# A change to a kernel

A Trainium2 kernel in Tile for eight cores. Each change is traced through the code before it is run; then its result is given, and at the end why.

## The inputs

From the reference program:

~~~python
D_MODEL = 1024
BATCH = 1
SEQ = 256
DEPTH = 2
N_Q_HEADS = 8
N_KV_HEADS = 2
GQA_GROUP = N_Q_HEADS // N_KV_HEADS
HEAD_DIM = 64
WINDOW = 128
WIN_BLOCK = 128
ROPE_THETA = 10000.0
MASK_VALUE = -1e30
HGRN_HEADS = 4
HGRN_KEY_DIM = 128
HGRN_VAL_DIM = 128
HGRN_CHUNK = 16
LOGF_MIN = -4.0
LB_FLOOR = 1e-30
N_GROUPS = 4
EXPERTS_PER_GROUP = 8
N_EXPERTS = N_GROUPS * EXPERTS_PER_GROUP
TOP_K = 2
D_EXPERT = 512
MOE_BLOCK = 128
NORM_EPS = 1e-6
ATTN_Q_W = N_Q_HEADS * HEAD_DIM
ATTN_KV_W = N_KV_HEADS * HEAD_DIM
HGRN_F_W = HGRN_HEADS * HGRN_KEY_DIM
HGRN_V_W = HGRN_HEADS * HGRN_VAL_DIM
SPLIT_SIZES = (ATTN_Q_W, ATTN_KV_W, ATTN_KV_W,
               HGRN_F_W, HGRN_F_W, HGRN_F_W, HGRN_V_W, HGRN_V_W,
               D_MODEL, D_MODEL)
IN_WIDTH = sum(SPLIT_SIZES)
kernel_name = "hybrid_swa_hgrn2_hmoe_encoder"
_drawn_inputs = setup_float32
def setup_float32(seed: int = 0) -> dict:
    key = jax.random.key(0)
    ks = jax.random.split(key, 18)
    f32 = jnp.float32
    nrm = lambda k, shape, scale: jax.random.normal(k, shape, f32) * scale
    return {
        "x": nrm(ks[0], (BATCH, SEQ, D_MODEL), 1.0),
        "attn_norm_g": 1.0 + nrm(ks[1], (DEPTH, D_MODEL), 0.02),
        "w_in": nrm(ks[2], (DEPTH, D_MODEL, IN_WIDTH), D_MODEL ** -0.5),
        "sink_logits": nrm(ks[3], (DEPTH, N_Q_HEADS), 0.5),
        "hgrn_lb_table": nrm(ks[4], (DEPTH, 2, HGRN_F_W), 0.5),
        "hgrn_norm_g": 1.0 + nrm(ks[5], (DEPTH, HGRN_V_W), 0.02),
        "w_up_attn": nrm(ks[6], (DEPTH, ATTN_Q_W, D_MODEL), ATTN_Q_W ** -0.5),
        "w_up_hgrn": nrm(ks[7], (DEPTH, HGRN_V_W, D_MODEL), HGRN_V_W ** -0.5),
        "w_out": nrm(ks[8], (DEPTH, D_MODEL, D_MODEL), D_MODEL ** -0.5),
        "ffn_norm_g": 1.0 + nrm(ks[9], (DEPTH, D_MODEL), 0.02),
        "w_router_group": nrm(ks[10], (DEPTH, D_MODEL, N_GROUPS), D_MODEL ** -0.5),
        "b_router_group": nrm(ks[11], (DEPTH, N_GROUPS), 0.01),
        "w_router_expert": nrm(ks[12], (DEPTH, N_GROUPS, D_MODEL, EXPERTS_PER_GROUP), D_MODEL ** -0.5),
        "b_router_expert": nrm(ks[13], (DEPTH, N_GROUPS, EXPERTS_PER_GROUP), 0.01),
        "w_expert_gate": nrm(ks[14], (DEPTH, N_EXPERTS, D_MODEL, D_EXPERT), D_MODEL ** -0.5),
        "w_expert_up": nrm(ks[15], (DEPTH, N_EXPERTS, D_MODEL, D_EXPERT), D_MODEL ** -0.5),
        "w_expert_down": nrm(ks[16], (DEPTH, N_EXPERTS, D_EXPERT, D_MODEL), D_EXPERT ** -0.5),
        "final_norm_g": 1.0 + nrm(ks[17], (D_MODEL,), 0.02),
    }
def setup_float32(seed=0):
    import zlib
    import numpy as np
    out = dict(_drawn_inputs(seed))
    spreads = {}
    factors = {'sink_logits': 8.0,
     'hgrn_norm_g': 3.063,
     'b_router_expert': 4.183,
     'final_norm_g': 8.206,
     'b_router_group': 2.853}
    for name, (base, spread) in spreads.items():
        noise = np.random.default_rng([zlib.crc32(name.encode()), seed]).standard_normal(out[name].shape)
        drawn = base * np.exp(spread * noise) if base else spread * noise
        out[name] = __import__('jax').numpy.asarray(drawn.astype(out[name].dtype))
    for name, factor in factors.items():
        out[name] = (out[name] * factor).astype(out[name].dtype)
    return out
def setup_inputs():
    return {k: jnp.asarray(v).astype(jnp.bfloat16) for k, v in setup_float32(0).items()}
~~~

## The kernel

This version passes the check below. Parts that the changes do not touch are left out, as marked.

~~~python
import contextlib
import numpy as np
from concourse import bass, mybir
AF = mybir.ActivationFunctionType
OP = mybir.AluOpType
AX = mybir.AxisListType
BF = mybir.dt.bfloat16
F32 = mybir.dt.float32
HF = mybir.dt.float16
U16 = mybir.dt.uint16
ALL = ("core_a", "core_b", "hbm")
GROUPS = [list(range(8))]
DEPTH = 2
CAP = 32
EPS = 1e-6
NEG = -1e30
def input_shard_spec():
    return {
        "sink_logits": (None, ALL),
        "hgrn_lb_table": (None, None, ("core_a", "core_b")),
        "hgrn_norm_g": (None, ALL),
        "w_up_attn": (None, None, ALL),
        "w_up_hgrn": (None, None, ALL),
        "w_out": (None, ALL, None),
        "w_expert_gate": (None, ALL, None, None),
        "w_expert_up": (None, ALL, None, None),
        "w_expert_down": (None, ALL, None, None),
    }
# ... lines 29 to 63 left out
def kernel(tc, ins, outs):
    nc = tc.nc
    V, S, PE, GP, SY = nc.vector, nc.scalar, nc.tensor, nc.gpsimd, nc.sync
# ... lines 67 to 69 left out
    with contextlib.ExitStack() as st:
        one = st.enter_context(tc.sbuf_pool(name="one", bufs=1))
        wpool = st.enter_context(tc.sbuf_pool(name="wexp", bufs=15))
        psum = st.enter_context(tc.psum_pool(name="psum", bufs=7))
        hot = st.enter_context(tc.psum_pool(name="hot", bufs=1))
        phase = [one]
        def T(shape, dt, name):
            return one.tile(list(shape), dt, name=name)
        def L(shape, dt, name):
            return phase[0].tile(list(shape), dt, name=name)
        def PS(dt=F32):
            return psum.tile([128, 512 if dt == F32 else 1024], dt, name="ps")
        def sync_dep(later, earlier):
            tc.add_manual_dep(
                later.ins,
                earlier.ins.name,
                mybir.DependencyInfo(mybir.DependencyClass.Sync, mybir.DependencyReason.DATA),
                reason="order",
            )
        hot_ps = hot.tile([128, 512], F32, name="hot")
        def warm(n, after=None):
            for _ in range(n):
                m = PE.matmul(hot_ps[:, :], cst[:, 0:128], cst[:, 0:512], start=True, stop=True)
                if after is not None:
                    sync_dep(m, after)
        chain = []
        def wdma(o, i, depth=4):
            d = SY.dma_start(out=o, in_=i)
            if len(chain) >= depth:
                tc.add_manual_dep(
                    d.ins,
                    chain[-depth].ins.name,
                    mybir.DependencyInfo(mybir.DependencyClass.Sync, mybir.DependencyReason.DATA),
                    reason="short weight queue",
                )
            chain.append(d)
# ... lines 106 to 113 left out
        def C(name):
            o, n = coff[name]
            return cst[:, o : o + n]
# ... lines 117 to 124 left out
        win, wup, wout, wr, we, rw = [], [], [], [], {}, []
# ... lines 126 to 150 left out
        def load_router(l):
            rg = T([128, 4, 2, 4], BF, "wrg")
            re = T([128, 4, 4, 2, 8], BF, "wre")
            wdma(
                rg[:].rearrange("p g c f -> p g (c f)"),
                ins["w_router_group"][l].rearrange("(g p c) f -> p g (c f)", g=4, c=2),
            )
            wdma(
                re[:].rearrange("p e g c f -> p (e g) (c f)"),
                ins["w_router_expert"][l].rearrange("e (g p c) f -> p (e g) (c f)", g=4, c=2),
            )
            rw.append((rg, re))
        def prep_router(l, after):
            rg, re = rw[l]
            rf = T([128, 4, 2, 36], F32, "wrf")
            sync_dep(S.copy(rf[:, :, :, 0:4], rg[:]), after)
            o = rf[:, :, :, 4:36].rearrange("p g c (e f) -> p (g c) e f", e=4)
            for e in range(4):
                sync_dep(S.copy(o[:, :, e, :], re[:, e].rearrange("p g c f -> p (g c) f")), after)
            wr.append(rf)
        def load_experts(l, kinds):
            for k in kinds:
                row = [wpool.tile([128, 4, 1024] if k == "down" else [128, 8, 512], BF, name="we") for _ in range(4)]
                we[l, k] = row
                n = row[0].shape[1] // 4
                pieces = [(e, h) for e in range(4) for h in range(4)]
                if k == "down":
                    pieces = [(e, h) for h in range(4) for e in range(4)]
                for e, h in pieces:
                    src = ins["w_expert_" + k][l, e].rearrange("(k p) f -> p k f", p=128)
                    wdma(row[e][:, n * h : n * h + n, :], src[:, n * h : n * h + n, :])
                    if extras:
                        SY.dma_start(out=extras[0][0], in_=extras.pop(0)[1])
# ... lines 184 to 203 left out
        def rstd(src, n, cols, name, scale):
            v = L([n, cols], F32, name + "v")
            V.tensor_scalar(v[:], src, scale, EPS, OP.mult, OP.add)
            r = L([n, cols], F32, name + "r")
            last_pow[0] = GP.tensor_tensor(r[:], v[:], mhalf[0:n, 0:cols], OP.pow)
            return r
        junk = L([128, 8, 260], HF, "mya")[:].rearrange("p a b -> p (a b)")
        junk0, junk1 = junk[:, 0:1024], junk[:, 1024:2048]
        ss0 = L([128, 2], F32, "ss0")
        S.activation(junk0, xf[:, 0, :], AF.Square, accum_out=ss0[:, 0:1])
        V.scalar_tensor_tensor(junk1, xf[:, 1, :], 1.0, xf[:, 1, :], OP.mult, OP.mult, accum_out=ss0[:, 1:2])
        V.tensor_copy(identb[:], C("ident"))
        smallT = PS(BF)
        PE.transpose(smallT[:, 0:16], small[0:16, :], identb[0:16, 0:16])
# ... lines 218 to 220 left out
        xn0 = L([128, 2, 1024], HF, "yrecv")
        warm(9)
        V.tensor_scalar(xn0[:, 0, :], xf[:, 0, :], r0[:, 0:1], None, OP.mult)
        V.tensor_scalar(xn0[:, 1, :], xf[:, 1, :], r0[:, 1:2], None, OP.mult)
        hT0 = L([128, 8, 256], HF, "mhT")
        for k4 in range(2):
            tp = PS(HF)
            for kk_ in range(4):
                k = 4 * k4 + kk_
                for a in range(2):
                    PE.transpose(
                        tp[:, 256 * kk_ + 128 * a : 256 * kk_ + 128 * a + 128],
                        xn0[:, a, 128 * k : 128 * k + 128],
                        C("ident"),
                    )
            for kk_ in range(4):
                k = 4 * k4 + kk_
                if k % 2:
                    S.activation(hT0[:, k, :], tp[:, 256 * kk_ : 256 * kk_ + 256], AF.Copy, scale=sc[:, k : k + 1])
                else:
                    V.tensor_scalar(hT0[:, k, :], tp[:, 256 * kk_ : 256 * kk_ + 256], sc[:, k : k + 1], None, OP.mult)
        identf = T([128, 128], F32, "identf")
        sync_dep(GP.tensor_copy(identf[:], C("ident")), last_pow[0])
        samef = T([128, 128], F32, "samef")
        sync_dep(GP.tensor_copy(samef[:], C("same_tok")), last_pow[0])
        GP.tensor_scalar(ltm[:], C("ge"), -1.0, 1.0, OP.mult, OP.add)
        for a, n_ in enumerate(("ge", "le")):
            GP.tensor_scalar(bias_win[:, 128 * a : 128 * a + 128], C(n_), 1e30, -1e30, OP.mult, OP.add)
        ones1 = T([128, 1], F32, "ones1")
        GP.memset(ones1[:], 1.0)
        onesb = T([128, 128], HF, "onesb")
        GP.memset(onesb[:], 1.0)
        lbm = T([128, 2], F32, "lbm")
        V.tensor_tensor(lbm[:], sc[:, 8:10], sc[:, 10:12], OP.max)
# ... lines 255 to 258 left out
        lbs = T([128, 2], F32, "lbs")
        V.tensor_tensor(lbs[:], lbe[:, 0:2], lbe[:, 2:4], OP.add)
        V.reciprocal(lbs[:], lbs[:])
        lb = T([128, 2, 2], F32, "lb")
# ... lines 263 to 265 left out
        fc = T([128, 4], F32, "fc")
        V.tensor_scalar(fc[:], lbv, -0.5, 0.5, OP.mult, OP.add)
        fa = T([128, 4], F32, "fa")
        V.tensor_scalar(fa[:], lbv, 1e-30, None, OP.max)
        V.tensor_tensor(fa[:], fa[:], fc[:], OP.add)
        e4 = float(np.exp(-4.0))
        fmin = T([128, 4], F32, "fmin")
        fci = T([128, 4], F32, "fci")
        V.tensor_scalar(fci[:], fc[:], 1e-30, None, OP.max)
        V.reciprocal(fci[:], fci[:])
        V.tensor_scalar(fmin[:], fa[:], -1.0, e4, OP.mult, OP.add)
        V.tensor_tensor(fmin[:], fmin[:], fci[:], OP.mult)
        ka = T([128, 4], F32, "ka")
        V.tensor_scalar(ka[:], fa[:], -0.5, 0.5, OP.mult, OP.add)
        kc = T([128, 4], F32, "kc")
        V.tensor_scalar(kc[:], fc[:], -0.5, None, OP.mult)
# ... lines 282 to 284 left out
        for d in range(2):
            for a in range(2):
                GP.memset(kp[d][a][:], 0.0)
        at = [T([128, 2, 128], HF, "at%d" % d) for d in range(2)]
        for d in range(2):
            GP.memset(at[d][:], 0.0)
        xs = T([128, 2, 257], F32, "xs")
        GP.memset(xs[:, :, 0:1], 0.0)
        sinkf = T([128, 2], F32, "sinkf")
        gvec = T([128, 4, 256], BF, "gvec")
        gc = T([128, 2, 2, 4], F32, "gc")
        brf = T([32, 2, 36], F32, "brf")
        xr = T([128, 256], F32, "xr0")
        def late_constants(after):
            sync_dep(V.tensor_copy(xr[:], xb[:]), after)
            sync_dep(V.tensor_copy(brf[:], brow[:]), after)
            ps = PS()
            for l in range(2):
                for c in range(2):
                    o = 8 * l + 4 * c
                    PE.matmul(ps[:, o : o + 4], rows[:, 1 + l, c:256:2], identb[0:4, 0:4], start=True, stop=True)
            sync_dep(V.tensor_copy(gc[:].rearrange("p l c g -> p (l c g)"), ps[:, 0:16]), after)
            for i in range(4):
                ps = PS()
                PE.matmul(ps[:, 0:256], C("grp")[0:4, :], rows[:, i, :], start=True, stop=True)
                sync_dep(S.copy(gvec[:, i, :], ps[:, 0:256]), after)
        def norm_stat(x, name, hot_n=0):
            junk = L([128, 256], F32, "junk")
            ss = L([128, 1], F32, name + "ss")
            S.activation(junk[:], x[:], AF.Square, accum_out=ss[:])
            ps = PS()
            warm(hot_n, PE.matmul(ps[:, 0:1], samef[:], ss[:], start=True, stop=True))
            return rstd(ps[:, 0:1], 128, 1, name, 1.0 / 1024)
        def gather(dst, sends):
            with tc.collective(replica_groups=GROUPS, shared_outs=[dst], sems=1) as cc:
                (sem,) = cc.sems
                inc = 0
                for o, i, kw in sends:
                    inc += cc.remote_dma_broadcast_einops(o, i, remote_sem=sem, **kw)
                cc.wait_inc(sem, inc, acquire=[dst])
        def reduce_tokens(make, x_old, name, overflow=None):
            ys = L([128, 2, 1024], HF, "ysend")
            yr = L([128, 2, 1024], HF, "yrecv")
            for a in range(2):
                for h in range(2):
                    o = ys[:, a, 512 * h : 512 * h + 512]
                    if h == 0:
                        sent = S.copy(o, make(a, h))
                    else:
                        V.tensor_copy(o, make(a, h))
            if overflow is None:
                warm(11, sent)
            else:
                overflow(ys)
            gather(yr[:], [(yr[:], ys[:], dict(rearrange="R (S p) a f -> S (R p) a f"))])
            acc = PS()
            for a in range(2):
                for g in range(4):
                    PE.matmul(
                        acc[32 * g : 32 * g + 32, 0:256],
                        C("sum%d" % a),
                        yr[:, a, 256 * g : 256 * g + 256],
                        start=(a == 0),
                        stop=(a == 1),
                        tile_position=(0, 32 * g),
                    )
            xn = T([128, 256], F32, name)
            sent = V.tensor_tensor(xn[:], acc[:, 0:256], x_old[:], OP.add)
            return xn
        def mixer(l, xr):
            tag = "m"
            w = win[l]
            if l == 0:
                def xk(k):
                    return hT0[:, k, :]
                def xt(k, a, j):
                    return hT0[:, k, 128 * a + 32 * j : 128 * a + 32 * j + 32]
            else:
                r = norm_stat(xr, tag, 4)
                hb = L([128, 256], HF, tag + "hb")
                V.scalar_tensor_tensor(hb[:], xr[:], r[:], gvec[:, 0, :], OP.mult, OP.mult)
                tp = PS(HF)
                for c in range(2):
                    PE.transpose(tp[:, 128 * c : 128 * c + 128], hb[:, 128 * c : 128 * c + 128], C("ident"))
                hs = L([128, 256], HF, tag + "hs")
                sent = V.tensor_copy(hs[:], tp[:, 0:256])
                warm(12, sent)
                hT = L([128, 8, 256], HF, tag + "hT")
                gather(hT[:], [(hT[:], hs[:], dict(repeat="R p f -> S p R f"))])
                hv = hT[:].rearrange("p r (c g q) -> p r c g q", c=2, g=4)
                def xk(k):
                    return hv[:, :, k % 2, k // 2, :]
                def xt(k, a, j):
                    return hv[:, 4 * a + j, k % 2, k // 2, :]
            def proj(dst, c0, n, tp=None):
                for k in range(8):
                    PE.matmul(dst, w[:, k, c0 : c0 + n], xk(k), start=(k == 0), stop=(k == 7), tile_position=tp)
# ... lines 382 to 387 left out
            proj(pqk[:, 0:256], 0, 128)
            with tc.manual_schedule(engines={mybir.EngineType.Activation}):
                th = L([128, 2, 256], F32, tag + "th")
                S.activation(th[:].rearrange("p a b -> p (a b)"), pz[:, :], AF.Tanh, scale=0.5)
                lf = L([128, 2, 256], F32, tag + "lf")
                kk = L([128, 2, 256], HF, tag + "kk")
                for d in range(2):
                    i = 2 * l + d
                    V.tensor_scalar(th[:, d, :], th[:, d, :], fmin[:, i : i + 1], None, OP.max)
                    GP.tensor_scalar(kk[:, d, :], th[:, d, :], kc[:, i : i + 1], ka[:, i : i + 1], OP.mult, OP.add)
                for d in range(2):
                    i = 2 * l + d
# ... lines 400 to 405 left out
                for i, n in enumerate(("q", "k")):
                    PE.matmul(pr[0:64, 256 * i : 256 * i + 256], C("sel_" + n), qc[:], start=True, stop=False)
                    PE.matmul(pr[0:64, 256 * i : 256 * i + 256], C("rot_" + n), qs[:], start=False, stop=True)
                pvi = PS()
                for a in range(2):
# ... lines 411 to 422 left out
                for d in range(2):
                    V.tensor_tensor_scan(
                        xs[:, d, 1:257], ones1[:].broadcast_to((128, 256)), lf[:, d, :], 0.0, OP.mult, OP.add
                    )
                tq = L([128, 256], F32, tag + "tq")
# ... lines 428 to 434 left out
                for d in range(2):
                    src = xs[:, d, 1:257] if d == 0 else xs[:, d, 0:256]
                    mid = xs[:, d, 16:257].rearrange("p (i c) -> p i c", c=1)[:, ::32, :]
                    V.tensor_tensor(
# ... lines 439 to 442 left out
                    )
                GP.tensor_tensor(du[:], xs[:, :, 16:257:16], xs[:, :, 0:256:16], OP.subtract)
                V.scalar_tensor_tensor(qh[:], tq[:], 1.0, pq[:, 0:256], OP.add, OP.mult)
                for d in range(2):
                    S.activation(ep[:, d, :], dd[:, d, :], AF.Exp)
# ... lines 448 to 451 left out
                for a in range(2):
                    b0 = 128 * a
                    mids = xs[:, 0, b0 + 16 : b0 + 128 : 32].unsqueeze(2).broadcast_to((128, 4, 4))
                    ends = xs[:, 0, b0 + 32 : b0 + 129 : 32].unsqueeze(1).broadcast_to((128, 4, 4))
                    GP.tensor_tensor(dx[:, 0, a], mids, ends, OP.subtract)
                    mids = xs[:, 1, b0 + 16 : b0 + 128 : 32].unsqueeze(2).broadcast_to((128, 4, 4))
                    beg = xs[:, 1, b0 : b0 + 128 : 32].unsqueeze(1).broadcast_to((128, 4, 4))
                    GP.tensor_tensor(dx[:, 1, a], beg, mids, OP.subtract)
                cen = xs[:, 0, 128:129].broadcast_to((128, 4))
                GP.tensor_tensor(dm[:, 0, 0], cen, xs[:, 0, 32:129:32], OP.subtract)
                GP.tensor_tensor(dm[:, 0, 1], xs[:, 0, 144:257:32], cen, OP.subtract)
                cen = xs[:, 1, 128:129].broadcast_to((128, 4))
                GP.tensor_tensor(dm[:, 1, 0], xs[:, 1, 128:256:32], cen, OP.subtract)
                GP.tensor_tensor(dm[:, 1, 1], cen, xs[:, 1, 16:128:32], OP.subtract)
                dxf = dx[:].rearrange("p d a i j -> p (d a i j)")
                V.tensor_scalar(dxf, dxf, 0.0, None, OP.min)
# ... lines 468 to 476 left out
                for a in range(2):
                    PE.matmul(
                        psc[:, 256 * a : 256 * a + 256],
                        qk[:, 128 * a : 128 * a + 128],
                        qk[:, 256:512],
                        start=True,
                        stop=False,
                    )
                    PE.matmul(
                        psc[:, 128 : 384][:, 128 * a : 128 * a + 128],
                        identb[:],
                        bias_win[:, 128 * a : 128 * a + 128],
                        start=False,
                        stop=True,
                    )
                vi = L([128, 2, 128], HF, tag + "vi")
# ... lines 493 to 500 left out
                sog = L([128, 256], F32, tag + "sog")
                V.scalar_tensor_tensor(sog[64:128, :], tog[64:128, :], 1.0, pog[64:128, 0:256], OP.add, OP.mult)
                mx = L([128, 2], F32, tag + "mx")
                sc3 = psc[:, :].rearrange("p (a s) -> p a s", a=2)
                V.reduce_max(mx[:], sc3, axis=AX.X)
                nm = L([128, 2], F32, tag + "nm")
                V.tensor_scalar(nm[:], mx[:], sinkf[:, l : l + 1], -1.0, OP.max, OP.mult)
# ... lines 508 to 519 left out
                def c32(ap):
                    return ap.rearrange("p (i c) -> p i c", c=32)
                qm, kx, qx = [], [], []
                for d in range(2):
                    eq, ek = (ep, en) if d == 0 else (en, ep)
                    q_ = L([128, 256], BF, tag + "qm%d" % d)
                    km = L([128, 256], BF, tag + "km%d" % d)
                    V.tensor_tensor(km[:], kk[:, d, :], ek[:, d, :], OP.mult)
                    V.tensor_tensor(q_[:], qh[:], eq[:, d, :], OP.mult)
                    for a in range(2):
                        diag = kp[d][a][:].rearrange("p i j c -> p (i j) c")[:, 0:16:5, :]
                        GP.tensor_copy(diag, c32(km[:, 128 * a : 128 * a + 128]))
                    ke = L([128, 256], BF, tag + "ke%d" % d)
                    sel = eu[:, d, 1:16:2] if d == 0 else eu[:, d, 0:16:2]
                    V.tensor_tensor(c32(ke[:]), c32(km[:]), sel.unsqueeze(2).broadcast_to((128, 8, 32)), OP.mult)
                    for a in range(2):
                        for i in range(4):
                            j0, j1 = (0, i) if d == 0 else (i + 1, 4)
                            if j1 <= j0:
                                continue
# ... lines 540 to 544 left out
                            )
                    ks, qsx = (0, 1) if d == 0 else (1, 0)
                    kx_ = L([128, 128], BF, tag + "kx%d" % d)
                    GP.tensor_tensor(
                        c32(kx_[:]),
                        c32(ke[:, 128 * ks : 128 * ks + 128]),
# ... lines 551 to 553 left out
                    qx_ = L([128, 128], BF, tag + "qx%d" % d)
                    GP.tensor_tensor(
                        c32(qx_[:]),
                        c32(q_[:, 128 * qsx : 128 * qsx + 128]),
# ... lines 558 to 564 left out
                for d in range(2):
                    pa = PS()
                    for a in range(2):
                        for i in range(4):
                            c0 = 128 * a + 32 * i
                            PE.matmul(
                                pa[:, c0 : c0 + 32],
                                kp[d][a][:, i].rearrange("p j c -> p (j c)"),
                                qm[d][:, c0 : c0 + 32],
                                start=True,
                                stop=True,
                            )
                    PE.matmul(pa[:, 256:384], kx[d][:], qx[d][:], start=True, stop=True)
                    m = C("le" if d == 0 else "ge").bitcast(U16)
                    V.copy_predicated(
                        at[d][:], m.unsqueeze(1).broadcast_to((128, 2, 128)), pa[:, 0:256].rearrange("p (a t) -> p a t", a=2)
                    )
                    S.copy(ao[:, d, :], pa[:, 256:384])
                V.tensor_tensor(den[:], den[:], es[:], OP.add)
                V.reciprocal(den[:], den[:])
                pn = L([128, 512], HF, tag + "pn")
# ... lines 586 to 590 left out
                for a in range(2):
                    o = po[64:128, 128 * a : 128 * a + 128]
                    kw = dict(tile_position=(0, 64))
                    PE.matmul(o, vi[:, a, 64:128], at[0][:, a, :], start=True, stop=False, **kw)
                    PE.matmul(o, vi[:, a, 64:128], at[1][:, a, :], start=False, stop=False, **kw)
                    PE.matmul(o, vi[:, 1 - a, 64:128], ao[:, 1 - a, :], start=False, stop=True, **kw)
                o2 = L([128, 256], BF, tag + "o2")
                S.activation(o2[64:128, :], po[64:128, 0:256], AF.Square)
                ptp = PS(HF)
                for a in range(2):
                    for b in range(2):
                        PE.transpose(
                            ptp[:, 256 * b + 128 * a : 256 * b + 128 * a + 128],
                            pn[:, 256 * a + 128 * b : 256 * a + 128 * b + 128],
                            C("ident"),
                        )
                pt = L([128, 512], HF, tag + "pt")
# ... lines 608 to 619 left out
                for a in range(2):
                    PE.matmul(
                        pss[:, a : a + 1], o2[64:128, 128 * a : 128 * a + 128], onesb[64:128, 0:1], start=True, stop=True
                    )
                sq = yp[:, 256:260].bitcast(BF)
                V.tensor_copy(sq[:, 0:2], pss[:, 0:2])
                sent = V.tensor_tensor(sq[:, 2:4], pss[:, 0:2], sq[:, 0:2], OP.subtract)
                tg = L([128, 2, 256], F32, tag + "th")[:].rearrange("p a b -> p (a b)")
                S.activation(tg, pg[:, :], AF.Tanh, scale=0.5)
                sg = L([128, 2, 256], F32, tag + "sg")[:].rearrange("p a b -> p (a b)")
                GP.tensor_scalar(sg, tg, 0.5, 0.5, OP.mult, OP.add)
            ya = L([128, 8, 260], HF, tag + "ya")
            gather(ya[:], [(ya[:], yp[:], dict(repeat="R p f -> S p R f"))])
            if l == 0:
                late_constants(sent)
            prep_router(l, sent)
            warm(8, sent)
            ssr = L([128, 2], F32, tag + "ssr")
            V.reduce_sum(ssr[:], ya[:, :, 256:260].bitcast(BF).rearrange("p r (h a) -> p a r h", h=2), axis=AX.XY)
            rs = rstd(ssr[:], 128, 2, tag + "h", 1.0 / 512)
            pua, puh = PS(), PS()
            for r_ in range(8):
                PE.matmul(pua[:, 0:256], wup[l][0:64, r_, :], ya[0:64, r_, 0:256], start=(r_ == 0), stop=(r_ == 7))
                PE.matmul(
                    puh[:, 0:256],
                    wup[l][64:128, r_, :],
                    ya[64:128, r_, 0:256],
                    start=(r_ == 0),
                    stop=(r_ == 7),
                )
            prs = PS()
            for a in range(2):
                PE.matmul(
                    prs[:, 128 * a : 128 * a + 128],
                    rs[:, a : a + 1].broadcast_to((128, 128)),
                    identf[:],
                    start=True,
                    stop=True,
                )
            m1 = L([128, 256], F32, tag + "m1")
            m2 = L([128, 256], F32, tag + "m2")
            mg = L([128, 256], HF, tag + "mg")
            for a in range(2):
                def half(ap):
                    return ap.rearrange("p (s a q) -> p s a q", s=8, a=2)[:, :, a, :]
                o = mg[:, 128 * a : 128 * a + 128].rearrange("p (s q) -> p s q", s=8)
                V.tensor_tensor(half(m1[:]), half(pua[:, 0:256]), half(sg[:, 0:256]), OP.mult)
                V.tensor_tensor(half(m2[:]), half(puh[:, 0:256]), half(sg[:, 256:512]), OP.mult)
                V.tensor_tensor(half(m2[:]), half(m2[:]), half(prs[:, 0:256]), OP.mult)
                V.tensor_tensor(o, half(m1[:]), half(m2[:]), OP.add)
            def make(a, h):
                ps = PS()
                PE.matmul(
                    ps[:, :], mg[:, 128 * a : 128 * a + 128], wout[l][:, 512 * h : 512 * h + 512], start=True, stop=True
                )
                return ps[:, :]
            return reduce_tokens(make, xr, "xr1")
        def moe(l, xr):
            tag = "e"
            tp = PS()
            for c in range(2):
                PE.transpose(tp[:, 128 * c : 128 * c + 128], xr[:, c:256:2], identf[:])
            hT = L([128, 256], F32, tag + "hT")
            V.tensor_tensor(
                hT[:].rearrange("p (k q) -> p k q", k=8),
                tp[:, 0:256].rearrange("p (k q) -> p k q", k=8),
                gc[:, l].rearrange("p c g -> p (c g)").unsqueeze(2).broadcast_to((128, 8, 32)),
                OP.mult,
            )
            r = norm_stat(xr, tag)
            hb = L([128, 256], HF, tag + "hb")
            hall = L([128, 2, 4, 256], HF, "hall")
            hv = hT[:].rearrange("p (c g q) -> p c g q", c=2, g=4)
            plg = PS()
            for k in range(8):
                PE.matmul(plg[0:32, 0:36], hv[:, k % 2, k // 2, :], wr[l][:, k // 2, k % 2, :], start=(k == 0), stop=(k == 7))
            lg = L([32, 36], F32, tag + "lg")
            sent = V.scalar_tensor_tensor(lg[:], plg[0:32, 0:36], r[0:32, :], brf[:, l, :], OP.mult, OP.add)
            V.scalar_tensor_tensor(hb[:], xr[:], r[:], gvec[:, 1 + l, :], OP.mult, OP.mult)
            warm(8, sent)
            big = L([32, 4], F32, tag + "big")
            V.tensor_scalar(big[:], lg[:, 0:4], float(2.0**100), None, OP.mult)
            gm = L([32, 1], F32, tag + "gm")
            V.reduce_max(gm[:], big[:], axis=AX.X)
            le = L([32, 4, 8], F32, tag + "le")
            V.scalar_tensor_tensor(
                le[:],
                big[:].unsqueeze(2).broadcast_to((32, 4, 8)),
                gm[:],
                lg[:, 4:36].rearrange("p (g e) -> p g e", g=4),
                OP.subtract,
                OP.add,
            )
            lef = le[:].rearrange("p g e -> p (g e)")
# ... lines 714 to 717 left out
            ngm = L([32, 1], F32, tag + "ngm")
            V.tensor_scalar(ngm[:], gm[:], -float(2.0**-100), None, OP.mult)
            ge = L([32, 4], F32, tag + "ge")
            pt = L([32, 1], F32, tag + "pt")
# ... lines 722 to 724 left out
            den = L([32, 1], F32, tag + "den")
            V.scalar_tensor_tensor(den[:], e2[:], 1.0, pt[:], OP.add, OP.mult)
            m2 = L([32, 32], F32, tag + "m2")
            V.tensor_scalar(m2[:], lef, t8[:, 1:2], e2[:], OP.is_equal, OP.mult)
            V.reciprocal(den[:], den[:])
            V.tensor_tensor(m1[:], m1[:], m2[:], OP.add)
            r1 = L([32, 32], F32, tag + "r1")
            sent = V.tensor_scalar(r1[:], m1[:], den[:], None, OP.mult)
            warm(5, sent)
            rm = L([128, 2, 4], F32, tag + "rm")
            with tc.collective(replica_groups=GROUPS, shared_outs=[hall[:], rm[:]], sems=2) as cc:
                inc = 0
                for g in range(4):
                    inc += cc.remote_dma_broadcast_einops(
                        hall[:, :, g, :],
                        hb[32 * g : 32 * g + 32, :],
                        remote_sem=cc.sems[0],
                        repeat="R (a p) f -> S (R p) a f",
                        sizes=dict(a=2),
                    )
                inc1 = cc.remote_dma_broadcast_einops(
                    rm[:], r1[:], remote_sem=cc.sems[1], rearrange="R (a p) (S e) -> S (R p) a e", sizes=dict(a=2)
                )
                cc.wait_inc(cc.sems[0], inc, acquire=[hall[:]])
                cc.wait_inc(cc.sems[1], inc1, acquire=[rm[:]])
            mk = L([128, 2, 4], HF, tag + "mk")
            V.tensor_scalar(mk[:], rm[:], 0.0, None, OP.is_gt)
            pps = PS()
            PE.matmul(pps[:, 0:4], ltm[:], mk[:, 0, :], start=True, stop=True)
            PE.matmul(pps[:, 4:8], ltm[:], mk[:, 1, :], start=True, stop=False)
            PE.matmul(pps[:, 4:8], onesb[:], mk[:, 0, :], start=False, stop=True)
            qp = L([128, 8], F32, tag + "qp")
            V.scalar_tensor_tensor(
                qp[:], pps[:, 0:8], 1.0, mk[:].rearrange("p a e -> p (a e)"), OP.add, OP.mult
            )
            hall2 = hall[:].rearrange("p a g f -> p a (g f)")
            cnt = PS()
            for a in range(2):
                PE.matmul(cnt[:, 0:4], onesb[:], mk[:, a, :], start=(a == 0), stop=(a == 1))
            cmax = L([128, 1], F32, tag + "cmax")
            V.reduce_max(cmax[:], cnt[:, 0:4], axis=AX.X)
            over = L([128, 1], F32, tag + "over")
            V.tensor_scalar(over[:], cmax[:], float(CAP), None, OP.is_gt)
            arm = L([128, 1], mybir.dt.int32, tag + "arm")
            V.scalar_tensor_tensor(arm[:], cmax[:], float(2 * CAP), over[:], OP.is_gt, OP.add)
            def columns(ps, x_, ws, n, c0):
                for k in range(n):
                    for e in range(4):
                        PE.matmul(
                            ps[32 * e : 32 * e + 32, :],
                            x_[:, k, 32 * e : 32 * e + 32],
                            ws[e][:, k, c0 : c0 + 512],
                            start=(k == 0),
                            stop=(k == n - 1),
                            tile_position=(0, 32 * e),
                        )
            def one_pass(q):
                oh = L([128, 2, 128], HF, "oh")
                def pairs(t):
                    return t[:].rearrange("p a (e c) -> p (a e) c", e=4)
                V.tensor_tensor(
                    pairs(oh),
                    q.unsqueeze(2).broadcast_to((128, 8, CAP)),
                    C("iota1").unsqueeze(1).broadcast_to((128, 8, CAP)),
                    OP.is_equal,
                )
                xg = L([128, 8, 128], HF, "xg")
                for k4 in range(2):
                    pg = PS()
                    for k in range(4):
                        c0 = 512 * k4 + 128 * k
                        for a in range(2):
                            PE.matmul(
                                pg[:, 128 * k : 128 * k + 128],
                                hall2[:, a, c0 : c0 + 128],
                                oh[:, a, :],
                                start=(a == 0),
                                stop=(a == 1),
                            )
                    o = xg[:, 4 * k4 : 4 * k4 + 4, :].rearrange("p k c -> p (k c)")
                    if k4 == 0:
                        S.copy(o, pg[:, :])
                    else:
                        V.tensor_copy(o, pg[:, :])
                ohw = L([128, 2, 128], HF, "ohw")
                V.tensor_tensor(
                    pairs(ohw),
                    pairs(oh),
                    rm[:].rearrange("p a e -> p (a e)").unsqueeze(2).broadcast_to((128, 8, CAP)),
                    OP.mult,
                )
                pw = PS(HF)
                for a in range(2):
                    PE.transpose(pw[:, 128 * a : 128 * a + 128], ohw[:, a, :], C("ident"))
                wtT = L([128, 2, 128], HF, "wtT")
                V.tensor_copy(wtT[:].rearrange("p a t -> p (a t)"), pw[:, 0:256])
                pgt, pup = PS(), PS()
                columns(pgt, xg, we[l, "gate"], 8, 0)
                tg = L([128, 512], F32, "etg")
                S.activation(tg[:], pgt[:, :], AF.Tanh, scale=0.5)
                sg = L([128, 512], F32, "esg")
                V.scalar_tensor_tensor(sg[:], tg[:], 1.0, pgt[:, :], OP.add, OP.mult)
                columns(pup, xg, we[l, "up"], 8, 0)
                hh = L([128, 512], HF, "ehh")
                hhT = L([128, 4, 128], HF, "ehhT")
                for f2 in range(2):
                    c = slice(256 * f2, 256 * f2 + 256)
                    V.scalar_tensor_tensor(hh[:, c], sg[:, c], 0.5, pup[:, c], OP.mult, OP.mult)
                    pt_ = PS(HF)
                    for f in range(2):
                        PE.transpose(
                            pt_[:, 128 * f : 128 * f + 128],
                            hh[:, 256 * f2 + 128 * f : 256 * f2 + 128 * f + 128],
                            C("ident"),
                        )
                    S.copy(hhT[:, 2 * f2 : 2 * f2 + 2, :].rearrange("p f c -> p (f c)"), pt_[:, 0:256])
                yy = L([128, 1024], HF, "yy")
                for h in range(2):
                    py = PS()
                    columns(py, hhT, we[l, "down"], 4, 512 * h)
                    for q_ in range(2):
                        c = slice(256 * q_, 256 * q_ + 256)
                        o = yy[:, 512 * h + 256 * q_ : 512 * h + 256 * q_ + 256]
                        if q_ == 0:
                            S.copy(o, py[:, c])
                        else:
                            V.tensor_copy(o, py[:, c])
                def make(a, h):
                    ps = PS()
                    PE.matmul(ps[:, :], wtT[:, a, :], yy[:, 512 * h : 512 * h + 512], start=True, stop=True)
                    return ps[:, :]
                return make
            make = one_pass(qp[:])
            def overflow(ys):
                E = mybir.EngineType
                engines = [E.PE, E.DVE, E.Activation]
                index = nc.values_load(arm[0:1, 0:1], engines=engines, min_val=0, max_val=2)
                for i in tc.Switch({e: index for e in engines}, 3):
                    for n in range((0, 1, 7)[i]):
                        V.tensor_scalar(qp[:], qp[:], -float(CAP), None, OP.add)
                        more = one_pass(qp[:])
                        for a in range(2):
                            for h in range(2):
                                o = ys[:, a, 512 * h : 512 * h + 512]
                                V.tensor_tensor(o, o, more(a, h), OP.add)
            return reduce_tokens(make, xr, "xr0", overflow)
        for l in range(DEPTH):
            if l == 0:
                load_experts(0, ("gate",))
                load_router(0)
                load_experts(0, ("up", "down"))
                xr = mixer(l, xr)
                load_mixer(1)
                load_router(1)
                first.close()
            else:
                with tc.sbuf_pool(name="mx1", bufs=1, reuse_waits="tile") as phase[0]:
                    xr = mixer(l, xr)
            with tc.sbuf_pool(name="me%d" % l, bufs=1, reuse_waits="tile") as phase[0]:
                xr = moe(l, xr)
            if l == 0:
                load_experts(1, ("gate", "up", "down"))
        with tc.sbuf_pool(name="fin", bufs=1, reuse_waits="tile") as phase[0]:
            r = norm_stat(xr, "fin")
            fb = L([128, 256], BF, "fb")
            V.scalar_tensor_tensor(fb[:], xr[:], r[:], gvec[:, 3, :], OP.mult, OP.mult)
            fall = L([128, 8, 256], BF, "fall")
            gather(fall[:], [(fall[:], fb[:], dict(repeat="R p f -> S p R f"))])
            ov = out[0].rearrange("(r q) (g f) -> g q r f", q=32, g=4)
            for g in range(4):
                (SY if g % 2 == 0 else S).dma_start(out=ov[g], in_=fall[32 * g : 32 * g + 32, :, :])
~~~

## The check

Each version is built for the chip and then run in the instruction-level simulator with its race detector on. The run must end, and the outputs must be finite and agree with the reference within bounds. A version can fail by a data race, a semaphore race, a deadlock, NaN or inf, wrong values, a read of memory that it has not written, or a refusal by the build. The simulator fills memory that was never written with NaN and refuses most reads of bytes that still belong to an earlier tile. Tile gives a tile its slot at its first write; tiles of one tag take their slots in the order in which the code first writes them, while other ready work may be reordered; a deadlock over slots is found when the kernel is built.

## Change 1, to the kernel above

~~~diff
--- before.py
+++ after.py
@@ -322,8 +322,7 @@
                 for o, i, kw in sends:
                     inc += cc.remote_dma_broadcast_einops(o, i, remote_sem=sem, **kw)
                 cc.wait_inc(sem, inc, acquire=[dst])
-        def reduce_tokens(make, x_old, name, overflow=None):
-            ys = L([128, 2, 1024], HF, "ysend")
+        def reduce_tokens(make, x_old, name, ys):
             yr = L([128, 2, 1024], HF, "yrecv")
             for a in range(2):
                 for h in range(2):
@@ -332,10 +331,7 @@
                         sent = S.copy(o, make(a, h))
                     else:
                         V.tensor_copy(o, make(a, h))
-            if overflow is None:
-                warm(11, sent)
-            else:
-                overflow(ys)
+            warm(11, sent)
             gather(yr[:], [(yr[:], ys[:], dict(rearrange="R (S p) a f -> S (R p) a f"))])
             acc = PS()
             for a in range(2):
@@ -673,7 +669,7 @@
                     ps[:, :], mg[:, 128 * a : 128 * a + 128], wout[l][:, 512 * h : 512 * h + 512], start=True, stop=True
                 )
                 return ps[:, :]
-            return reduce_tokens(make, xr, "xr1")
+            return reduce_tokens(make, xr, "xr1", L([128, 2, 1024], HF, "ysend"))
         def moe(l, xr):
             tag = "e"
             tp = PS()
@@ -762,11 +758,10 @@
             for a in range(2):
                 PE.matmul(cnt[:, 0:4], onesb[:], mk[:, a, :], start=(a == 0), stop=(a == 1))
             cmax = L([128, 1], F32, tag + "cmax")
-            V.reduce_max(cmax[:], cnt[:, 0:4], axis=AX.X)
             over = L([128, 1], F32, tag + "over")
-            V.tensor_scalar(over[:], cmax[:], float(CAP), None, OP.is_gt)
             arm = L([128, 1], mybir.dt.int32, tag + "arm")
-            V.scalar_tensor_tensor(arm[:], cmax[:], float(2 * CAP), over[:], OP.is_gt, OP.add)
+            ys = L([128, 2, 1024], HF, "ysend")
+            GP.memset(ys[:], 0.0)
             def columns(ps, x_, ws, n, c0):
                 for k in range(n):
                     for e in range(4):
@@ -778,8 +773,8 @@
                             stop=(k == n - 1),
                             tile_position=(0, 32 * e),
                         )
-            def one_pass(q):
-                oh = L([128, 2, 128], HF, "oh")
+            def pick(q, n):
+                oh = L([128, 2, 128], HF, "oh" + n)
                 def pairs(t):
                     return t[:].rearrange("p a (e c) -> p (a e) c", e=4)
                 V.tensor_tensor(
@@ -788,7 +783,7 @@
                     C("iota1").unsqueeze(1).broadcast_to((128, 8, CAP)),
                     OP.is_equal,
                 )
-                xg = L([128, 8, 128], HF, "xg")
+                xg = L([128, 8, 128], HF, "xg" + n)
                 for k4 in range(2):
                     pg = PS()
                     for k in range(4):
@@ -806,7 +801,7 @@
                         S.copy(o, pg[:, :])
                     else:
                         V.tensor_copy(o, pg[:, :])
-                ohw = L([128, 2, 128], HF, "ohw")
+                ohw = L([128, 2, 128], HF, "ohw" + n)
                 V.tensor_tensor(
                     pairs(ohw),
                     pairs(oh),
@@ -816,10 +811,14 @@
                 pw = PS(HF)
                 for a in range(2):
                     PE.transpose(pw[:, 128 * a : 128 * a + 128], ohw[:, a, :], C("ident"))
-                wtT = L([128, 2, 128], HF, "wtT")
+                wtT = L([128, 2, 128], HF, "wtT" + n)
                 V.tensor_copy(wtT[:].rearrange("p a t -> p (a t)"), pw[:, 0:256])
-                pgt, pup = PS(), PS()
+                return xg, wtT
+            def gate(xg, pgt):
                 columns(pgt, xg, we[l, "gate"], 8, 0)
+                return pgt
+            def ffn(xg, pgt):
+                pup = PS()
                 tg = L([128, 512], F32, "etg")
                 S.activation(tg[:], pgt[:, :], AF.Tanh, scale=0.5)
                 sg = L([128, 512], F32, "esg")
@@ -849,25 +848,35 @@
                             S.copy(o, py[:, c])
                         else:
                             V.tensor_copy(o, py[:, c])
-                def make(a, h):
-                    ps = PS()
-                    PE.matmul(ps[:, :], wtT[:, a, :], yy[:, 512 * h : 512 * h + 512], start=True, stop=True)
-                    return ps[:, :]
-                return make
-            make = one_pass(qp[:])
-            def overflow(ys):
-                E = mybir.EngineType
-                engines = [E.PE, E.DVE, E.Activation]
-                index = nc.values_load(arm[0:1, 0:1], engines=engines, min_val=0, max_val=2)
-                for i in tc.Switch({e: index for e in engines}, 3):
-                    for n in range((0, 1, 7)[i]):
-                        V.tensor_scalar(qp[:], qp[:], -float(CAP), None, OP.add)
-                        more = one_pass(qp[:])
-                        for a in range(2):
-                            for h in range(2):
-                                o = ys[:, a, 512 * h : 512 * h + 512]
-                                V.tensor_tensor(o, o, more(a, h), OP.add)
-            return reduce_tokens(make, xr, "xr0", overflow)
+                return yy
+            def give(wtT, yy, more, a, h):
+                ps = PS()
+                c = slice(512 * h, 512 * h + 512)
+                if more is not None:
+                    PE.matmul(ps[:, :], C("ident"), more[:, a, c], start=True, stop=False)
+                PE.matmul(ps[:, :], wtT[:, a, :], yy[:, c], start=(more is None), stop=True)
+                return ps[:, :]
+            xg, wtT = pick(qp[:], "")
+            V.reduce_max(cmax[:], cnt[:, 0:4], axis=AX.X)
+            V.tensor_scalar(over[:], cmax[:], float(CAP), None, OP.is_gt)
+            V.scalar_tensor_tensor(arm[:], cmax[:], float(2 * CAP), over[:], OP.is_gt, OP.add)
+            pgt = gate(xg, hot_ps)
+            E = mybir.EngineType
+            engines = [E.PE, E.DVE, E.Activation]
+            index = nc.values_load(arm[0:1, 0:1], engines=engines, min_val=0, max_val=2)
+            for i in tc.Switch({e: index for e in engines}, 3):
+                for n in range((0, 1, 7)[i]):
+                    V.tensor_scalar(qp[:], qp[:], -float(CAP), None, OP.add)
+                    xo, wo = pick(qp[:], "o")
+                    yo = ffn(xo, gate(xo, PS()))
+                    for a in range(2):
+                        for h in range(2):
+                            o = ys[:, a, 512 * h : 512 * h + 512]
+                            V.tensor_tensor(o, o, give(wo, yo, None, a, h), OP.add)
+            if l == 0:
+                load_experts(1, ("gate", "up", "down"))
+            yy = ffn(xg, pgt)
+            return reduce_tokens(lambda a, h: give(wtT, yy, ys, a, h), xr, "xr0", ys)
         for l in range(DEPTH):
             if l == 0:
                 load_experts(0, ("gate",))
@@ -882,8 +891,6 @@
                     xr = mixer(l, xr)
             with tc.sbuf_pool(name="me%d" % l, bufs=1, reuse_waits="tile") as phase[0]:
                 xr = moe(l, xr)
-            if l == 0:
-                load_experts(1, ("gate", "up", "down"))
         with tc.sbuf_pool(name="fin", bufs=1, reuse_waits="tile") as phase[0]:
             r = norm_stat(xr, "fin")
             fb = L([128, 256], BF, "fb")
~~~

### Trace

1. Hunks in diff order.
 - `reduce_tokens` takes `ys` as an argument and always runs `warm(11, sent)` on `hot_ps`.
 - The mixer passes `L([128, 2, 1024], HF, "ysend")`.
 - In `moe`, the `cmax`/`over`/`arm` ops move below `pick`; `ys` is created and cleared by `GP.memset`.
 - `one_pass` splits into `pick` (tags `oh`, `xg`, `ohw`, `wtT`, plus the suffix "o"), `gate` and `ffn`.
 - `give` adds `ys` through an identity matmul.
 - The main gate product goes into `hot_ps`, and the Switch moves before the main `ffn`.
 - `load_experts(1, ...)` moves between the Switch and the main `ffn`.

2. Mixer call. `L(...)` is evaluated with `phase[0]` still the mixer's pool, so tag `ysend` is where it was. `reduce_tokens` writes all four quarters of it before `gather`, and the `warm` branch is the one it took before. This hunk alters nothing for the mixer.

3. Does every byte of `ys` have a writer before its first read in `moe`? `GP.memset(ys[:], 0.0)` covers 128 x 2 x 1024 halves in SBUF, which GpSimd may write. In arm 0 the first reader is `PE.matmul(ps[:, :], C("ident"), more[:, a, c], start=True, stop=False)`, which sees zeros. In arms 1 and 2, `V.tensor_tensor(o, o, give(...), OP.add)` reads zeros on the first trip and sums afterwards. Both are tile accesses that Tile tracks.

4. In-place use. For (a,h) = (0,0), `give` reads `ys[:, 0, 0:512]` on PE into a fresh `ps`, the second matmul adds `wtT[:, 0, :]` times `yy[:, 0:512]`, and then `S.copy(o, ...)` overwrites that same quarter. The copy needs the stopped PSUM result, hence the read of `ys` is over. (0,1) uses 512:1024 and VectorE; (1,1), the last, is the same with a=1. No quarter is read after its overwrite except by the gather, which depends on all four writes.

5. The arithmetic of that sum. `ident.T @ ys` puts token t of half a on partition t; `wtT[:, a, :].T @ yy` has tokens on the same axis and 512 columns. One output is 512 fp32, one bank. The first matmul carries `start=True` on all 128 partitions and the second `start=False` on the same region, so the bits are set and it accumulates, as the Trainium skill's PSUM page states. In the arms, `more` is None and one matmul has both flags. `C("ident")` is a two-byte constant already used with HF operands. The total is overflow plus first pass, as before.

6. `hot_ps` as `pgt`. Can a warm matmul destroy it between gate and Tanh? In code order `warm(5, sent)` comes before the collective and the gate, and `warm(11, sent)` comes in `reduce_tokens`, after `ffn`. All use the one tile `hot_ps`, so write-after-write and write-after-read are tracked: the gate follows the earlier warm matmuls, and the later ones wait for Tanh and for `V.scalar_tensor_tensor(sg...)`. The later warm matmuls also depend on an `S.copy` of the finished result. No warm call stands in the Switch.

7. Gate product flags. For k=0 each e starts its own quadrant 32e..32e+31; k=3 accumulates; k=7 stops. Four column tiles write disjoint quadrants with the full row range. `start` clears only bits of the written quadrant, so the other experts' sums survive. Tanh on ScalarE precedes the VectorE read because the latter takes `tg`. No two engines meet on the bank.

8. The Switch. Operations inside are V, PE and S only: `pick`, `gate`, `ffn`, `give` contain no GP or SY call, matching `engines`. Arm 1 makes one trip, arm 2 seven: `qp` goes down by 32, 64, ... 224, covering 256 places. The main `xg` and `wtT` were made by `pick(qp[:], "")` earlier, under tags other than `xgo` and `wtTo`, so neither the `qp` updates nor the arms' tiles touch them. `pgt` sits in its own pool, so the arms cannot rotate it away.

9. A new case: up and down weights may be first read inside an arm that is not taken. If PE counted those DMA waits as already met, the main `ffn` could run early. The Tile description gives Tile every semaphore and schedules such a block as one unit; how clocks are joined after it is not printed. The old code already had conditional writes of `ys` read later by the gather. That leaves an uncertainty, with no line making it a failure.

10. `arm`. `cnt` is filled before `pick`, and `reduce_max` now follows two `pg` and one `pw` tile. At most a few of the 7 `ps` slots are live, so no slot cycle arises. `cmax`, `over` and `arm` are all written before `values_load`.

11. Tags reused in `ffn`: `etg`, `esg`, `ehh`, `ehhT`, `yy` have one slot each. In arm 2, trip 2's first `etg` write waits for trip 1's reads, which need nothing later. The main `ffn` writes them after the arms; the arms' last reader of `yy` is `give(wo, yo, ...)`, inside the arm. No cycle.

12. Weight slots: 15, tag `we`. Layer 0 fills tiles 1 to 12 (gate, up, down). Gate of layer 1: tiles 13, 14, 15 are free, tile 16 needs gate0 e0. Up: 17, 18, 19 need gate0 e1..e3, and 20 needs up0 e0. Down: 21, 22, 23 need up0 e1..e3, and 24 needs down0 e0. Does tile 20, written in code before the main `ffn` reads up0, deadlock? Its DMA waits for its slot, and the `wdma` chain holds those behind it. The up0 readers are PE matmuls needing `xg`, up0 and PSUM, with up0 loaded by earlier SY entries; none depends on tile 20. After `columns(pup, ...)`, slots 4 to 7 come free; tile 24 then follows the down matmuls. Gate0's readers (main gate and arms) lie ahead of the load. `we` is keyed by layer, so `we[0, "up"]` still names the old tiles.

13. Does anything else wait behind SY there? The next SY work after these is the final output. If the gather used SY, it would still follow `ffn`, so the wait runs one way.

14. Space. Growth is `oho` 0.5, `xgo` 2, `ohwo` 0.5, `wtTo` 0.5: 3.5 KiB per partition in `me`. Its tiles come to about 31 KiB, while `mx1`, opened beside the same `one` and `wexp`, has over 37 KiB of printed tiles alone. The space is there. `_consts` and `load_mixer` are partly unseen and unchanged.

15. Weighing: no fault was found. The riskiest new access is the early load over up0's slots, closed by the slot wait of tile 20 and by PE readers that need nothing from SY at or behind tile 20; next is `hot_ps` as a live result, closed by the position of `warm(11, sent)` after `ffn`. The remaining doubt is Tile's handling of waits around the Switch. The version is expected to pass.

Verdict before the run: it passes the check (chance of passing: 77 in 100).

### Result

The version passed the check.

## Why change 1 passed

A near version deadlocked:

~~~text
concourse.bass_interp.DeadlockException: Deadlock detected!
Tile ps_949 (needed by I-944, BassTileSwitchBlock from kernel.py::868) is waiting for a slot of tag 'ps' (without tag= or offset=, a tile's tag is its name) of pool 'psum' (bufs=7); only 1 of that tag's slots is held (by ps_899), but this control-flow block can't start until as many are free as its body uses.
[cut]
~~~

From that version to this one:

~~~diff
--- before.py
+++ after.py
@@ -815,6 +815,5 @@
                 V.tensor_copy(wtT[:].rearrange("p a t -> p (a t)"), pw[:, 0:256])
                 return xg, wtT
-            def gate(xg):
-                pgt = PS()
+            def gate(xg, pgt):
                 columns(pgt, xg, we[l, "gate"], 8, 0)
                 return pgt
@@ -862,5 +861,5 @@
             V.tensor_scalar(over[:], cmax[:], float(CAP), None, OP.is_gt)
             V.scalar_tensor_tensor(arm[:], cmax[:], float(2 * CAP), over[:], OP.is_gt, OP.add)
-            pgt = gate(xg)
+            pgt = gate(xg, hot_ps)
             E = mybir.EngineType
             engines = [E.PE, E.DVE, E.Activation]
@@ -870,5 +869,5 @@
                     V.tensor_scalar(qp[:], qp[:], -float(CAP), None, OP.add)
                     xo, wo = pick(qp[:], "o")
-                    yo = ffn(xo, gate(xo))
+                    yo = ffn(xo, gate(xo, PS()))
                     for a in range(2):
                         for h in range(2):
~~~

The easiest place to break was the gate result kept alive across the Switch. The main gate product is written before the block and read after it, by `S.activation(tg[:], pgt[:, :], AF.Tanh, scale=0.5)` in the main `ffn`. The message states the rule: a control-flow block cannot start until as many slots of a tag are free as its body uses.

In the near version `gate` took its own `pgt = PS()`, a `ps` tile. At the Switch that one tile still held one of the 7 slots. It is the message's ps_899, since the repair takes this tile alone out of tag `ps` and the deadlock goes. Its release comes only after its two reads in the main `ffn`, which is placed after the block. The message reports one slot held and the block still waiting, so the body uses all seven. The block waited for the slot and the slot's release lay behind the block.

Here `pgt = gate(xg, hot_ps)` puts the value in pool `hot`, tag `hot`, so no `ps` tile has to outlive the start of the block. The arm's own gate tile, `gate(xo, PS())`, is allocated and read inside the body. `hot_ps` keeps the value because no `warm` call stands between the gate and the two reads in `ffn`; `warm(11, sent)` follows them.

On a chip. No chip run of this version is shown, and a pass in the simulator leaves that open.

The trace in hindsight. Step 8 touched the deciding line with "`pgt` sits in its own pool, so the arms cannot rotate it away", but for rotation, not for the block's demand for free slots. Step 10 is false in its test: "At most a few of the 7 `ps` slots are live, so no slot cycle arises". The near version had one of seven live at the block and deadlocked; what counts, with a body that uses all seven, is that no `ps` tile is held past the block's start. Step 14's two totals come out only if a KiB is taken as 1,000 bytes: unpadded, the printed tiles are about 30.2 KiB in `me` with the growth and about 36.6 KiB in `mx1`, so "over 37 KiB of printed tiles alone" is false. Some lines of both are left out, so neither total is complete; its growth of 3.5 KiB recounts correctly. Step 9 left the Switch's waits open as unknown builder behaviour; the pass settles that doubt only for the arms that this run took, which are not printed. It bears out step 12: the weight slots do not deadlock when the kernel is built.

To carry over. When a value that the arms do not use is moved to live across a Switch in Tile, and the arms use only tiles of its tag that they allocate themselves, check that this tag still has as many free slots as the body uses, because the block does not start before that, even if most are free.
